# A change to a kernel

A Trainium2 kernel in raw Bass. Each change is traced through the code before it is run; then its result is given, and at the end why.

## The inputs

From the reference program:

~~~python
D_MODEL = 1024
BATCH = 1
SEQ = 1024
DEPTH = 1
DEC_BATCH = 8
DEC_SEQ = 8
PAST_LEN = 8192
PAGE_SIZE = 128
CONV_DIM = D_MODEL // 2
CONV_W = 3
GLA_HEADS = 4
GLA_DK = D_MODEL // 2
GLA_DV = D_MODEL
GLA_HEAD_K = GLA_DK // GLA_HEADS
GLA_HEAD_V = GLA_DV // GLA_HEADS
GLA_GATE_RANK = 16
GLA_GATE_TAU = 16.0
GLA_CHUNK = 16
PEER_HEADS = 8
PEER_NKEYS = 128
PEER_EXPERTS = PEER_NKEYS * PEER_NKEYS
PEER_QDIM = 256
PEER_HALF = PEER_QDIM // 2
PEER_TOPK = 16
PEER_BLOCK = 128
N_MOD = 6
EPS = 1e-6
IN_SIZES = (CONV_DIM, CONV_DIM, CONV_DIM, GLA_DK, GLA_DK, GLA_DV, GLA_DV, D_MODEL, D_MODEL, GLA_GATE_RANK)
W_IN_COLS = sum(IN_SIZES)
kernel_name = "hybrid_conv_gla_peer_decoder_step"
_drawn_inputs = setup_inputs
def setup_inputs(seed: int = 0) -> dict:
    key = jax.random.key(seed)
    ks = jax.random.split(key, 26)
    def nrm(k, shape, scale):
        return jax.random.normal(k, shape, jnp.float32) * scale
    def gain(k, width):
        return 1.0 + nrm(k, (DEPTH, width), 0.05)
    return {
        'x_prompt': nrm(ks[0], (BATCH, SEQ, D_MODEL), 1.0),
        'x_sample': nrm(ks[1], (DEC_BATCH, DEC_SEQ, D_MODEL), 1.0),
        'c_prompt': nrm(ks[2], (BATCH, D_MODEL), 1.0),
        'c_sample': nrm(ks[3], (DEC_BATCH, D_MODEL), 1.0),
        'state_conv': nrm(ks[4], (DEPTH, DEC_BATCH, CONV_W - 1, CONV_DIM), 1.0),
        'state_gla': nrm(ks[5], (DEPTH, DEC_BATCH, GLA_HEADS, GLA_HEAD_K, GLA_HEAD_V), 1.0),
        'norm_mix_pre': gain(ks[6], D_MODEL),
        'norm_mix_post': gain(ks[7], D_MODEL),
        'norm_ffn_pre': gain(ks[8], D_MODEL),
        'norm_ffn_post': gain(ks[9], D_MODEL),
        'w_ada': nrm(ks[10], (DEPTH, D_MODEL, N_MOD * D_MODEL), 0.5 * D_MODEL ** -0.5),
        'b_ada': nrm(ks[11], (DEPTH, N_MOD * D_MODEL), 0.02),
        'w_in': nrm(ks[12], (DEPTH, D_MODEL, W_IN_COLS), D_MODEL ** -0.5),
        'conv_w': nrm(ks[13], (DEPTH, CONV_W, CONV_DIM), CONV_W ** -0.5),
        'conv_b': nrm(ks[14], (DEPTH, CONV_DIM), 0.02),
        'w_alpha': nrm(ks[15], (DEPTH, GLA_GATE_RANK, GLA_DK), GLA_GATE_RANK ** -0.5),
        'b_alpha': nrm(ks[16], (DEPTH, GLA_DK), 0.1),
        'gla_norm_w': gain(ks[17], GLA_DV),
        'w_proj_a': nrm(ks[18], (DEPTH, CONV_DIM, D_MODEL), CONV_DIM ** -0.5),
        'w_proj_b': nrm(ks[19], (DEPTH, GLA_DV, D_MODEL), GLA_DV ** -0.5),
        'w_out': nrm(ks[20], (DEPTH, D_MODEL, D_MODEL), D_MODEL ** -0.5),
        'peer_wq': nrm(ks[21], (DEPTH, D_MODEL, PEER_HEADS * PEER_QDIM), D_MODEL ** -0.5),
        'peer_subkeys': nrm(ks[22], (DEPTH, PEER_HEADS, 2, PEER_NKEYS, PEER_HALF), PEER_HALF ** -0.5),
        'peer_u': nrm(ks[23], (DEPTH, PEER_EXPERTS, D_MODEL), D_MODEL ** -0.5),
        'peer_v': nrm(ks[24], (DEPTH, PEER_EXPERTS, D_MODEL), PEER_HEADS ** -0.5),
    }
def setup_inputs(seed=0):
    import zlib
    import numpy as np
    out = dict(_drawn_inputs(seed))
    spreads = {}
    factors = {'norm_ffn_post': 3.907, 'conv_b': 2.772}
    for name, (base, spread) in spreads.items():
        noise = np.random.default_rng([zlib.crc32(name.encode()), seed]).standard_normal(out[name].shape)
        drawn = base * np.exp(spread * noise) if base else spread * noise
        out[name] = __import__('jax').numpy.asarray(drawn.astype(out[name].dtype))
    for name, factor in factors.items():
        out[name] = (out[name] * factor).astype(out[name].dtype)
    return out
~~~

## The kernel

This version passes the check below. Parts that the changes do not touch are left out, as marked.

~~~python
import numpy as np
import concourse.bass as bass
from concourse import mybir
from concourse.alu_op_type import AluOpType as ALU
from contextlib import ExitStack
F32 = mybir.dt.float32
F32R = mybir.dt.float32r
BF16 = mybir.dt.bfloat16
U32 = mybir.dt.uint32
ACT = mybir.ActivationFunctionType
AX = mybir.AxisListType
P = 128
D = 1024
KD = D // P
SEQ = 1024
NSEQ, LSEQ = 8, 8
T = SEQ + NSEQ * LSEQ
NC = 1 + NSEQ
NT = -(-T // P)
TAIL = T - (NT - 1) * P
NST = NT - 1 + NSEQ
TB = [(0, 384), (384, 384), (768, 320)]
CC = D // 2 // P
CW = 3
H, DK, DV = 4, 128, 256
RANK = 16
# ... lines 27 to 29 left out
HK = PH * TOPK
STRIPS = ((0, 0, 1, 16), (16, 1, 4, 8), (40, 4, 16, 4))
PAIRED = 88
GR = 32
# ... lines 34 to 40 left out
class Steps:
    def __init__(self, eng, sem, base=0):
        self.eng, self.sem, self.base, self.n = eng, sem, base, 0
    def __call__(self, ins, passed=None):
# ... lines 45 to 47 left out
        if passed is not None:
            self.eng.sem_inc(passed, 1)
# ... lines 50 to 55 left out
def chunk_masks():
# ... lines 57 to 59 left out
    for kind, (n, size) in enumerate([(P, P), (TAIL, LSEQ)]):
        ok = (j < n) & (i < n)
        for l in range(LV):
            half = 1 << l
# ... lines 64 to 84 left out
    def sb(self, name, shape, dt=F32, side="left"):
        return self.tensors.enter_context(self.nc.sbuf_tensor(f"{self.name}_{name}", shape, dt, side=side))
# ... lines 87 to 93 left out
    def sem(self, name):
        self.sems.append(self.nc.alloc_semaphore(f"{self.name}_{name}"))
        return self.sems[-1]
# ... lines 97 to 104 left out
        for sem in self.flow.cleared:
            self.nc.release_semaphore(sem)
        for sem in self.sems:
# ... lines 108 to 119 left out
    for bank, (t0, n) in zip(banks, TB):
# ... lines 121 to 126 left out
def split(nc, pool, hi, lo, raw, high, low, count):
    nc.gpsimd.tensor_copy(hi, raw).then_inc(high, 1)
    pool.wait_ge(high, count)
    nc.gpsimd.tensor_tensor(lo, raw, hi.bitcast(F32), ALU.subtract).then_inc(low, 1)
def norm_roots(nc, act, s, banks, root, eps, width=D, base=0):
    for bank, (t0, n) in zip(banks, TB):
        nc.scalar.activation(root[:, t0:t0 + n], bank[:, 0:n], ACT.Ln, bias=eps[:, 0:1],
                             scale=1.0 / width).then_inc(s["logged"], 1)
    act.wait_ge(s["logged"], base + len(TB))
    nc.scalar.activation(root[:, :], root[:, :], ACT.Exp, scale=-0.5).then_inc(s["rooted"], 1)
def norm_sems(sc, tag=""):
    return {n: sc.sem(tag + n) for n in ("squared", "summed", "logged", "rooted")}
def condition_phase(nc, A, G):
    with Scope(nc, "cond") as sc:
        WN, NBUF, CT = 512, 2, P // 4
# ... lines 142 to 148 stand in the diff
        w = sc.sb("w", [P, NBUF, KD, WN])
        c = sc.sb("c", [P, KD, NC])
        silu_c = sc.sb("silu_c", [P, KD, NC])
        rows_mod = sc.sb("rows_mod", [P, 2, WN])
        mod = sc.sb("mod", [P, 2 * KD, NC])
        bias = sc.sb("bias", [P, 2 * KD])
        gains = sc.sb("gains", [P, KD])
        gain = sc.sb("gain", [P, KD, NC])
        sq = sc.sb("sq", [P, 4, T])
        shares = sq[:, 0, :]
# ... lines 159 to 173 stand in the diff
        def _(sp):
            for k in range(KD):
                sp.dma_start(x[:, k, :], A["x"][k]).then_inc(x_in[k], 16)
                if k == 1:
                    for dst, src in ((c, A["cond"]), (folds, A["folds"]), (bias, A["ada_bias"]), (gains, A["gains"])):
# ... lines 179 to 190 stand in the diff
                sp.wait_ge(done, k + 1)
                sp.wait_ge(mapped, 2 * (k + 1))
                for part in PARTS:
                    sp.dma_start(A["h1"][part.index, :, k, 0:part.n], x[:, k, part.first:part.first + part.n]).then_inc(kept, 16)
                for i in range(4, NL):
                    if k == 2 * i - 3:
                        sp.wait_ge(r_out, i + 1)
                        sp.dma_start(A["sums"][i - 4], rows_mod[:, i % 2, :]).then_inc(kept, 16)
            sp.wait_ge(kept, 16 * (1 + NL - 4) + 16 * KD * len(PARTS))
        @block.gpsimd
        def _(pool):
            nc.gpsimd.memset(G["ones"][:, :], 1.0).then_inc(ready, 1)
            nc.gpsimd.memset(quarter[:, :], 1.0 / CT).then_inc(ready, 1)
            nc.gpsimd.memset(G["eps"][:, :], EPS).then_inc(ready, 1)
            nc.gpsimd.memset(G["one"][:, :], 1.0).then_inc(ready, 1)
            nc.gpsimd.memset(G["ident"][:, :], 0.0).then_inc(ready, 1)
            pool.wait_ge(ready, 5)
            nc.gpsimd.affine_select(out=G["ident"][:, :], in_=G["ident"][:, :], compare_op=ALU.not_equal,
# ... lines 209 to 216 stand in the diff
        @block.scalar
        def _(act):
            def put_rows(i):
# ... lines 220 to 226 stand in the diff
                    act.wait_ge(ns["summed"], 1)
                nc.scalar.activation(sq[:, k % 4, :], x[:, k, :], ACT.Square).then_inc(ns["squared"], 1)
            act.wait_ge(small_in, 64)
            nc.scalar.activation(silu_c[:], c[:], ACT.Sigmoid).then_inc(sig, 1)
# ... lines 231 to 233 left out
            for b, (t0, m) in enumerate(TB):
                nc.scalar.activation(shares[:, t0:t0 + m], PS[:, 4 + b, 0:m], ACT.Copy).then_inc(shared, 1)
# ... lines 236 to 238 left out
            for b, (t0, m) in enumerate(TB):
                nc.scalar.activation(root[:, t0:t0 + m], PS[:, 4 + b, 0:m], ACT.Ln, bias=G["eps"][:, 0:1],
                                     scale=1.0 / D).then_inc(ns["logged"], 1)
            put_rows(1)
            act.wait_ge(ns["logged"], len(TB))
            nc.scalar.activation(root[:, :], root[:, :], ACT.Exp, scale=-0.5).then_inc(ns["rooted"], 1)
            for k in range(KD):
                act.wait_ge(normed, k + 1)
                for a, b in ((0, EARLY), (LATE, T)):
                    nc.scalar.activation(x[:, k, a:b], tmp[:, k % 2, a:b], ACT.Identity, bias=shift[:, k, 0:1],
                                         scale=gain[:, k, 0:1]).then_inc(mapped, 1)
                act.wait_ge(mapped, 2 * (k + 1))
                act.wait_ge(done, k + 1)
                nc.scalar.activation(h_hi[:, k, :], x[:, k, :], ACT.Copy).then_inc(high, 1)
                if k in ROWS_AT:
                    put_rows(ROWS_AT[k])
        @block.tensor
# ... lines 256 to 274 stand in the diff
                pe.wait_ge(ns["squared"], 4 * half + 4)
                for b, (t0, m) in enumerate(TB):
                    for j in range(4):
                        last = nc.tensor.matmul(PS[j * CT:(j + 1) * CT, 4 + b, 0:m], G["ones"][:, 0:CT], sq[:, j, t0:t0 + m],
                                                start=(half == 0), stop=(half == 1), skip_group_check=True)
# ... lines 280 to 284 left out
            product(0)
            pe.wait_ge(shared, len(TB))
            for b, (t0, m) in enumerate(TB):
                last = nc.tensor.matmul(PS[:, 4 + b, 0:m], quarter[:, :], shares[:, t0:t0 + m], start=True, stop=True)
            last.then_inc(folded, 1)
            product(1)
# ... lines 291 to 313 stand in the diff
            nc.vector.memset(cond_cols[:], 0.0).then_inc(cleared, 1)
            nc.vector.memset(low[:, :], 1.0).then_inc(cleared, 1)
            dve.wait_ge(cleared, 2)
            dve.wait_ge(sig, 1)
            nc.vector.tensor_tensor(cond_cols[:, :, 0:NC], silu_c[:], c[:], ALU.mult).then_inc(silu, 1)
            dve.wait_ge(small_in, 64)
            def modulation(i):
# ... lines 321 to 327 stand in the diff
                ks = slice(half * NF, (half + 1) * NF)
                dve.wait_ge(mod_out, 2 * half + 2)
                step(nc.vector.scalar_tensor_tensor(out=gain[:, ks, :], in0=mod[:, KD + half * NF:KD + (half + 1) * NF, :], scalar=1.0,
                                                    in1=gains[:, ks][:, :, None].broadcast_to([P, NF, NC]), op0=ALU.add, op1=ALU.mult))
            def modulate(k):
                if k >= 2:
                    dve.wait_ge(mapped, 2 * (k - 1))
                    dve.wait_ge(done, k - 1)
# ... lines 336 to 340 left out
                nc.vector.tensor_tensor(otail, tail, per_sequence(shift[:, k, 1:NC]), ALU.add).then_inc(done, 1)
# ... lines 342 to 347 left out
            dve.wait_ge(ns["rooted"], 1)
            for k in range(KD):
                modulate(k)
                if k:
                    lows(k - 1)
                if 2 <= k < 4:
                    modulation(k)
# ... lines 355 to 371 stand in the diff
        g_hi, g_lo = sc.sb("g_hi", [P, NT, DK], F32R), sc.sb("g_lo", [P, NT, DK], F32R)
        soft = sc.sb("soft", [P, NT, DK])
        r = sc.sb("r", [P, 2, T])
        o = sc.sb("o", [P, 2, T])
# ... lines 376 to 378 left out
        least = r[:].rearrange("p e t -> p (e t)")[:, 0:NT * DK].rearrange("p (t d) -> p t d", d=DK)
# ... lines 380 to 382 left out
        S = sc.sb("S", [P, DV])
# ... lines 384 to 391 left out
        kTs = E[0:TAIL, 1, 0:NSEQ, :]
        sg = v[:].rearrange("p t e -> p (t e)")[:, 0:2 * T].rearrange("p (e t) -> p e t", e=2)
        flat = soft[:].rearrange("p t d -> p (t d)")[:, 0:T]
# ... lines 395 to 401 stand in the diff
        bank = lambda b: PS[:, b]
        tiles = [(t, rows(t), 0 if t < NT - 1 else 1) for t in range(NT)]
        assert NT % 2
        PIECES = [(e, t0, n) for e in range(2) for t0, n in TB]
# ... lines 406 to 411 left out
        def _(sp):
            sp.sem_inc(M["st_free"], 1)
            sp.sem_inc(M["o_free"], 1)
            def bring(i, b):
                sp.dma_start(w[:, b % 2], A["w_heads"][i, b]).then_inc(w_in[b % 2], 16)
# ... lines 417 to 421 left out
            for b in range(2, NW):
                sp.wait_ge(M["low_part"], b - 1)
# ... lines 424 to 427 left out
            def put(i):
# ... lines 429 to 432 left out
                sp.sem_inc(M["st_free"], 1)
# ... lines 434 to 436 left out
            with sp.Fori(1, H) as i:
                for b in range(2):
                    sp.wait_ge(M["low_part"], NW * i + b - 1)
                    bring(i, b)
                states(i - 1)
                for b in range(2, 4):
                    sp.wait_ge(M["low_part"], NW * i + b - 1)
                    bring(i, b)
                put(i - 1)
                for b in range(4, NW):
                    sp.wait_ge(M["low_part"], NW * i + b - 1)
                    bring(i, b)
                sp.wait_ge(M["ob_saved"], 16 * len(PARTS) * i)
                sp.sem_inc(M["o_free"], 1)
            states(H - 1)
            put(H - 1)
            sp.wait_ge(M["ob_saved"], 16 * len(PARTS) * H)
        @block.gpsimd
        def _(pool):
            def halves(i, b, ahead=0):
# ... lines 457 to 461 left out
                else:
                    pool.wait_ge((M["q_mm"], M["k_mm"])[b - 4], 3 * i + 3)
                pool.sem_inc(M["passed"], 1)
                hi, lo = (v_hi, v_lo) if 2 <= b < 4 else (qk_hi, qk_lo)
                split(nc, pool, hi[:, b % 2], lo[:, b % 2], w[:, b % 2], M["high"], M["low_part"], NW * i + NW * ahead + b + 1)
            pool.sem_inc(M["high"], 2)
            pool.sem_inc(M["low_part"], 2)
# ... lines 469 to 476 left out
        def _(pe):
            pe.sem_inc(M["r_mm"], 6)
            pe.sem_inc(M["v_mm"], NT)
            def query(a, b):
                for s in range(a, b):
                    p, kk = divmod(s, KD)
                    t0, size = TB[p]
                    hi, lo = h_hi[:, kk, t0:t0 + size], h_lo[:, kk, t0:t0 + size]
                    nc.tensor.matmul(PS[:, p, 0:size], qk_hi[:, 0, kk, :], hi, start=(kk == 0), stop=False)
                    nc.tensor.matmul(PS[:, p, 0:size], qk_hi[:, 0, kk, :], lo, start=False, stop=False)
                    last = nc.tensor.matmul(PS[:, p, 0:size], qk_lo[:, 0, kk, :], hi, start=False, stop=(kk == KD - 1))
                    if kk == KD - 1:
                        last.then_inc(M["q_mm"], 1)
            def head(i, following):
# ... lines 491 to 496 stand in the diff
                for t, n, _ in tiles:
                    last = nc.tensor.matmul(PS[:, t // 4, t % 4 * DK:(t % 4 + 1) * DK],
                                            low[:, col(t):col(t) + P], w_alpha[:, bass.ds(i * DK, DK)],
                                            start=True, stop=True)
                last.then_inc(M["z_mm"], 1)
                pe.wait_ge(M["low_part"], NW * i + 4)
# ... lines 503 to 515 left out
                def fill(j, first=0, end=KD):
                    for s in range(filled[j] + first, min(filled[j] + end, filled[j + 1])):
                        p, kk = divmod(s, KD)
                        e, t0, size = PIECES[p]
                        if kk == 0:
                            if t0 == 0:
                                pe.wait_ge(M["low_part"], NW * i + 5 + e)
                            pe.wait_ge(M["r_out"], 6 * i + p + 1)
# ... lines 524 to 538 left out
                def results(t, n, kind):
# ... lines 540 to 548 left out
                    for e in range(2):
                        last = nc.tensor.matmul(PS[:, 6, e * P:e * P + n], v[0:n, t, e * P:(e + 1) * P],
                                                sT[0:n, 0:n], start=(t == 0 and e == 0), stop=True,
                                                skip_group_check=True)
# ... lines 553 to 564 left out
                for t, n, kind in tiles:
                    Q, K = Q2[t % 2], K2[t % 2]
                    if following and t == NT - 1:
                        pe.wait_ge(M["e_exp"], NT * i + NT)
                        pe.wait_ge(M["low_part"], NW * i + NW + 1)
# ... lines 570 to 573 left out
                    nc.tensor.transpose(PS[:, 5, 0:DK], K[:, LV, :], G["ident"][:, :]).then_inc(M["t_mm"], 1)
                    if t >= 1:
                        pe.wait_ge(M["masked"], NT * i + t)
# ... lines 577 to 604 left out
                pe.wait_ge(M["masked"], NT * i + NT)
                for s in range(NSEQ):
                    if following:
                        query(4 + 2 * s, 6 + 2 * s)
# ... lines 609 to 613 left out
                if following:
                    query(4 + 2 * NSEQ, 3 * KD)
                pe.wait_ge(M["sq_ready"], i + 1)
                pe.wait_ge(M["st_out"], NST * (i + 1))
                for b, (t0, n) in enumerate(TB):
                    for e, src in enumerate((q, k)):
# ... lines 620 to 627 stand in the diff
        @block.scalar
        def _(act):
            act.sem_inc(M["rooted"], 1)
            act.sem_inc(M["r_out"], 1)
            act.wait_ge(M["small_in"], 112)
            nc.scalar.activation(sums[:], E[:, 0], ACT.Copy).then_inc(M["masks_set"], 1)
            nc.scalar.activation(sums_s[:], E[0:TAIL, 1, :, 0:TAIL], ACT.Copy).then_inc(M["masks_set"], 1)
            act.wait_ge(M["masks_set"], 2)
            with act.Fori(0, H) as i:
                for b, (t0, n) in enumerate(TB):
                    act.wait_ge(M["q_mm"], 3 * i + 1 + b)
                    nc.scalar.activation(q[:, t0:t0 + n], PS[:, b, 0:n], ACT.Copy,
                                         scale=float(DK) ** -0.5).then_inc(M["q_out"], 1)
# ... lines 641 to 644 left out
                nc.scalar.activation(soft[0:TAIL, NT - 1, :], PS[0:TAIL, 2, 0:DK], ACT.Abs).then_inc(M["z_abs"], 1)
# ... lines 646 to 650 left out
                for t, n, _ in tiles:
                    act.wait_ge(M["v_mm"], NT * i + t + 1 + NT)
                    nc.scalar.activation(v[0:n, t, :], PS[0:n, 3 + t % 3, 0:DV], ACT.Copy).then_inc(M["v_out"], 1)
                    if t == 3:
                        act.wait_ge(M["g_ready"], 4 * i + 2)
                        nc.scalar.activation(g_hi[:, 0:NT - 1, :], soft[:, 0:NT - 1, :], ACT.Copy).then_inc(M["g_high"], 1)
                        nc.scalar.activation(g_hi[0:TAIL, NT - 1, :], soft[0:TAIL, NT - 1, :],
                                             ACT.Copy).then_inc(M["g_high"], 1)
                def emptied(j):
                    for p in range(filled[j] // KD, filled[j + 1] // KD):
                        e, t0, size = PIECES[p]
                        act.wait_ge(M["r_mm"], 6 * i + p + 1 + 6)
                        nc.scalar.activation(r[:, e, t0:t0 + size], r_bank(p), ACT.Copy).then_inc(M["r_out"], 1)
# ... lines 664 to 670 left out
                def output(t, n, kind):
# ... lines 672 to 674 left out
                    nc.scalar.activation(o[:, :, col(t):col(t) + n],
                                         PS[:, 6, 0:2 * P].rearrange("p (e i) -> p e i", e=2)[:, :, 0:n],
                                         ACT.Copy).then_inc(M["o_out"], 1)
# ... lines 678 to 680 left out
                for t, n, kind in tiles:
# ... lines 682 to 686 left out
                    nc.scalar.activation(kT[0:n, :], PS[0:n, 5, 0:DK], ACT.Copy).then_inc(M["t_out"], 1)
# ... lines 688 to 694 left out
                act.wait_ge(M["sums"], i + 1)
                norm_roots(nc, act, {"logged": M["logged"], "rooted": M["rooted"]}, [bank(5), bank(6), bank(7)], flat,
                           G["eps"], DV, 3 * i)
                act.wait_ge(M["st_mm"], NST * (i + 1))
# ... lines 699 to 704 stand in the diff
                step = Steps(dve, M["own"], OWN * i)
                for b, (t0, n) in enumerate(TB):
                    dve.wait_ge(M["k_mm"], 3 * i + 1 + b)
                    nc.vector.tensor_copy(k[:, t0:t0 + n], PS[:, 3 + b, 0:n]).then_inc(M["k_out"], 1)
                dve.wait_ge(M["z_mm"], i + 1)
                full = PS[:, 0:2, :].rearrange("p b (t d) -> p (b t) d", d=DK)
                nc.vector.tensor_scalar(least[:, 0:NT - 1, :], full, 0.0, 1.0 / TAU, ALU.min, ALU.mult).then_inc(M["z_min"], 1)
                nc.vector.tensor_scalar(least[0:TAIL, NT - 1, :], PS[0:TAIL, 2, 0:DK], 0.0, 1.0 / TAU,
# ... lines 713 to 717 left out
                for gg, low_z, _, _ in parts:
                    nc.vector.scalar_tensor_tensor(out=gg, in0=gg, scalar=-1.0 / TAU, in1=low_z, op0=ALU.mult,
                                                   op1=ALU.add).then_inc(M["g_ready"], 1)
                dve.wait_ge(M["g_high"], 2 * i + 2)
# ... lines 722 to 737 left out
                def state(t, n, kind):
# ... lines 739 to 741 left out
                    else:
                        dve.wait_ge(M["st_out"], NST * i + t)
                        nc.vector.scalar_tensor_tensor(out=S[:, :], in0=S[:, :], scalar=decayed[:, t % 4:t % 4 + 1],
                                                       in1=ST, op0=ALU.mult,
                                                       op1=ALU.add).then_inc(M["st_out"], 1)
# ... lines 747 to 749 left out
                for t, n, kind in tiles:
# ... lines 751 to 753 left out
                    nc.vector.tensor_tensor(prod[0:n, :, 0:n],
                                            PS[0:n, 3:5, :].rearrange("p b (l i) -> p (b l) i", i=P)[:, :, 0:n],
                                            PAIRS[kind][0:n, :, 0:n], ALU.mult).then_inc(M["masked"], 1)
                    dve.wait_ge(M["masked"], NT * i + t + 1)
                    for d, width in enumerate((4, 2)):
                        nc.vector.tensor_tensor(prod[0:n, 0:width, 0:n], prod[0:n, 0:width, 0:n], prod[0:n, width:2 * width, 0:n],
                                                ALU.add).then_inc(M["halved"], 1)
                        dve.wait_ge(M["halved"], 2 * (NT * i + t) + d + 1)
                    if t >= 1:
                        dve.wait_ge(M["o_mm"], NT * i + t)
                    nc.vector.tensor_tensor(sT[0:n, 0:n], prod[0:n, 0, 0:n], prod[0:n, 1, 0:n], ALU.add).then_inc(M["s_red"], 1)
# ... lines 765 to 773 left out
                for s in range(NSEQ):
                    dve.wait_ge(M["st_mm"], NST * i + NT + s)
                    nc.vector.scalar_tensor_tensor(out=Ss[:, s, :], in0=Ss[:, s, :],
                                                   scalar=Et[:, LV, (s + 1) * LSEQ - 1:(s + 1) * LSEQ],
                                                   in1=ST if s % 2 else PS[:, 4, 0:DV], op0=ALU.mult,
                                                   op1=ALU.add).then_inc(M["st_out"], 1)
                dve.wait_ge(M["rooted"], i + 2)
# ... lines 781 to 791 left out
FRONT = 4
# ... lines 793 to 803 left out
class Stream:
    def __init__(self, sc, sources, raws=2, pairs=4):
        self.sources, self.raws, self.pairs = sources, raws, pairs
        self.raw = sc.sb("w", [P, raws, KD, P])
        self.hi, self.lo = sc.sb("w_hi", [P, pairs, KD, P], F32R), sc.sb("w_lo", [P, pairs, KD, P], F32R)
        self.landed = [sc.sem(f"w_in{b}") for b in range(raws)]
        self.high, self.low, self.used = sc.sem("w_high"), sc.sem("w_low"), sc.sem("w_used")
    def bring(self, sp, i):
        if i < len(self.sources):
            if i >= self.raws:
                sp.wait_ge(self.low, i - self.raws + 1)
            src = self.sources[i]
            sp.dma_start(self.raw[:, i % self.raws, 0:src.shape[1]], src).then_inc(self.landed[i % self.raws], 16)
    def make_high(self, nc, act, i):
        if i < len(self.sources):
# ... lines 819 to 822 left out
            nc.scalar.activation(self.hi[:, i % self.pairs, 0:nk], self.raw[:, i % self.raws, 0:nk], ACT.Copy).then_inc(self.high, 1)
    def make_low(self, nc, pool, i):
        if i < len(self.sources):
            nk = self.sources[i].shape[1]
            pool.wait_ge(self.high, i + 1)
            nc.gpsimd.tensor_tensor(self.lo[:, i % self.pairs, 0:nk], self.raw[:, i % self.raws, 0:nk],
                                    self.hi[:, i % self.pairs, 0:nk].bitcast(F32), ALU.subtract).then_inc(self.low, 1)
    def start(self, nc, sp=None, act=None, pool=None):
# ... lines 831 to 837 left out
    def product(self, nc, pe, i, out, x, between):
        nk = self.sources[i].shape[1]
        w_hi, w_lo = self.hi[:, i % self.pairs], self.lo[:, i % self.pairs]
        pe.wait_ge(self.low, i + 1)
        for k in range(nk):
            pe.wait_ge(x.low, x.lows(k))
            nc.tensor.matmul(out, w_hi[:, k, :], x.hi[:, k, :], start=(k == 0), stop=False)
            nc.tensor.matmul(out, w_hi[:, k, :], x.lo[:, k, :], start=False, stop=False)
            last = nc.tensor.matmul(out, w_lo[:, k, :], x.hi[:, k, :], start=False, stop=(k == nk - 1))
            if k == nk - 1:
                last.then_inc(self.used, 1)
            between(k + 1, nk)
class Halves:
    def __init__(self, sc, tag, chunks, n, group, source=None, twin=None, landed=None):
        self.groups, self.group, self.source = chunks // group, group, source
        self.raw, self.lo = twin or sc.twin(f"{tag}_in", [P, chunks, n])
        self.hi = sc.sb(f"{tag}_hi", [P, chunks, n], F32R)
        self.landed = landed or ([sc.sem(f"{tag}_in{g}") for g in range(self.groups)] if source else None)
        self.high, self.low = sc.sem(f"{tag}_high"), sc.sem(f"{tag}_low")
# ... lines 857 to 863 left out
    def make_high(self, nc, act, only=None):
# ... lines 865 to 868 left out
    def make_low(self, nc, dve, only=None):
# ... lines 870 to 877 left out
        self.nc, self.A, self.G, self.PS = nc, A, G, G["PS"]
# ... lines 879 to 887 left out
        self.M = {n: sc.sem(n) for n in names}
# ... lines 889 to 896 left out
        self.before = [next(n for n, k in enumerate(self.tokens) if k[0] == u) for u in range(NT)] + [T]
# ... lines 898 to 906 left out
    def steps(self, engine, upto, end=T):
# ... lines 908 to 923 left out
        nc, M, PS = self.nc, self.M, self.PS
# ... lines 925 to 943 left out
        nc, M, PS = self.nc, self.M, self.PS
# ... lines 945 to 958 left out
        nc, M = self.nc, self.M
# ... lines 960 to 978 left out
        nc, M, PS = self.nc, self.M, self.PS
# ... lines 980 to 1010 left out
        nc, M, A = self.nc, self.M, self.A
        for n in self.steps("sp", upto):
# ... lines 1013 to 1035 left out
class Modulation:
    AT = (8, 12, 17, 22, 29, 33)
    LINES = ((GATE1, 0.0), (SHIFT2, 0.0), (GAIN2, 1.0))
    def __init__(self, nc, A, G, gat, sc):
        self.nc, self.A, self.G, self.PS = nc, A, G, G["PS"]
        WN = 512
# ... lines 1042 to 1047 left out
        self.folds = gat.y[:, KD * P // 4:KD * P // 4 + NC]
# ... lines 1049 to 1078 left out
    def product(self, pe, s):
        CT = P // 4
        for c in self.here(s):
            if c == 0:
                pe.wait_ge(self.cols_in, 32)
            if c < 2:
                continue
            b = (c - 2) % 4
            pe.wait_ge(self.w_in[b], 16 * ((c - 2) // 4) + 16)
            if c >= 4:
                pe.wait_ge(self.rows_out, c - 3)
            for k in range(KD):
                j = k % 4
                last = self.nc.tensor.matmul(self.PS[j * CT:(j + 1) * CT, c % 2, :], self.cols[:, k, :], self.w[b][:, k, :],
                                             start=(k < 4), stop=(k >= 4), skip_group_check=True)
            last.then_inc(self.used, 1)
        for c in self.here(s - 1):
            if c < 2:
                pe.wait_ge(self.rows_in[c], 16)
            else:
                pe.wait_ge(self.rows_out, c - 1)
            if c >= 2:
                pe.wait_ge(self.added, c - 1)
            self.nc.tensor.matmul(self.PS[0:NC, 2 + c % 2, :], self.folds, self.rows[c % 2],
                                  start=True, stop=True).then_inc(self.folded, 1)
# ... lines 1104 to 1121 left out
class LastGate:
    AT = (4, 9, 14, 19)
    WN = 256
    def __init__(self, nc, A, G, sc, later):
        self.nc, self.A, self.PS, self.later, WN = nc, A, G["PS"], later, self.WN
# ... lines 1127 to 1132 left out
    def fetch(self, sp, s):
        for r in self.here(s + 3):
            half = slice(r % 2 * self.WN, (r % 2 + 1) * self.WN)
# ... lines 1136 to 1146 left out
    def product(self, pe, s):
        CT = P // 4
        for r in self.here(s):
            pe.wait_ge(self.w_in, 16 * r + 16)
            if r:
                pe.wait_ge(self.rowed, r)
            for k in range(KD):
                j = k % 4
                last = self.nc.tensor.matmul(self.PS[j * CT:(j + 1) * CT, FRONT + 1, 0:self.WN], self.later.cols[:, k, :], self.w[:, k, :],
                                             start=(k < 4), stop=(k >= 4), skip_group_check=True)
            last.then_inc(self.used, 1)
        for r in self.here(s - 1):
            pe.wait_ge(self.rowed, r + 1)
            if r:
                pe.wait_ge(self.added, r)
            self.nc.tensor.matmul(self.PS[0:NC, FRONT + 2, 0:self.WN], self.later.folds, self.row[:, :],
                                  start=True, stop=True).then_inc(self.folded, 1)
# ... lines 1164 to 1180 left out
        self.nc, self.A, self.G, self.gat, self.x2, self.junk = nc, A, G, gat, x2, junk
        self.ss, self.root = work[:, 0:2], work[:, 2:4]
        self.squared, self.logged, self.rooted, self.scaled, self.done = (
            sc.sem(f"fin_{q}") for q in "squared logged rooted scaled done".split())
# ... lines 1185 to 1218 left out
        self.lo, self.hi, self.steps = lo, hi, steps
# ... lines 1220 to 1232 left out
        PS = G["PS"]
# ... lines 1234 to 1243 left out
        bank = lambda j: PS[:, FRONT + j % 4, 0:n]
# ... lines 1245 to 1354 left out
def merge_phase(nc, A, G, part, gat, w, w0, a_in, gates, later, lo, hi):
    with Phase(nc, f"merge{part.index}", G["flow"]) as sc:
        n, PS = part.n, G["PS"]
# ... lines 1358 to 1361 left out
        part_out, done = sc.sem("part_out"), sc.sem("done")
        block = sc.block()
        bank = lambda j: PS[:, FRONT + j % 4, 0:n]
# ... lines 1365 to 1419 left out
def out_phase(nc, A, G, part, gat, w, w0, merged, m_rows, brought, lo, hi):
    with Phase(nc, f"out{part.index}", G["flow"]) as sc:
        n, PS = part.n, G["PS"]
# ... lines 1423 to 1429 left out
        bank = lambda j: PS[0:part.rows[j % nt], FRONT + j % 4, 0:WC]
# ... lines 1431 to 1455 left out
        def _(pe):
            gat.spread(pe, turns.before())
            for j in range(NJ):
# ... lines 1459 to 1464 left out
                for k in range(KD):
                    pe.wait_ge(x.low, x.lows(k))
                    w_hi, w_lo = w.hi[:, at:at + 2, k, :], w.lo[:, at:at + 2, k, :]
# ... lines 1468 to 1494 left out
def norm_phase(nc, A, G, part, gat, m_rows, brought, junk, work, ended, h, lo, hi):
    with Phase(nc, f"norm{part.index}", G["flow"]) as sc:
        PS, nt = G["PS"], len(part.tiles)
        R = part.rows
# ... lines 1499 to 1503 left out
        row_mm, squared, logged, rooted, gated, x2_done, gained, h2_done, t_mm, high = (sc.sem(q) for q in (
# ... lines 1505 to 1573 left out
        turned = lambda i, e: PS[:, FRONT + e, :].rearrange("p (k t) -> p k t", k=4)[:, :, 0:R[i]]
# ... lines 1575 to 1648 left out
        n, PS = part.n, G["PS"]
# ... lines 1650 to 1778 left out
        self.hi, self.lo = sc.sb("h_hi", [P, KD, n], F32R), sc.sb("h_lo", [P, KD, n], F32R)
        self.low, self.tiles = sc.sem("low"), tiles
    def lows(self, k):
        return 2 * self.tiles
def pick_phase(nc, A, G, part, gat, best, place, ended, later, following, brought, lo, hi):
    with Phase(nc, f"pick{part.index}", G["flow"]) as sc:
        PS, nt = G["PS"], len(part.tiles)
# ... lines 1786 to 1788 left out
        half = [sc.sb(f"half{q}", [P, HK], U32) for q in range(2)]
# ... lines 1790 to 1794 left out
        route = sc.sb("route", [P, 3, HK])
        pair = sc.sb("pair", [P, 2, P])
        diff, total = sc.sb("diff", [P, PH, TOPK]), sc.sb("total", [P, PH])
        own, d_out, e_out, r_mm, r_out, d_set = (sc.sem(q) for q in "own d_out e_out r_mm r_out d_set".split())
# ... lines 1799 to 1852 left out
                        last = nc.tensor.transpose(PS[:, FRONT, e * P:(e + 1) * P], route[:, e, :], G["ident"][:, :])
# ... lines 1854 to 1873 left out
        def _(dve):
# ... lines 1875 to 1941 left out
            for j in range(NJ):
# ... lines 1943 to 1954 left out
                if q == 1 and i:
                    dve.wait_ge(r_out, 2 * i)
                    nc.vector.scalar_tensor_tensor(out=gat.idx[:, (u0 + i - 1) % gat.NIDX, :], in0=pair[:, 0, :], scalar=float(NK), in1=pair[:, 1, :],
                                                   op0=ALU.mult, op1=ALU.add).then_inc(gat.M["idx_set"], 1)
            assert step.n == OPS * nt
def last_phase(nc, A, G, gat):
    with Scope(nc, "fin") as sc:
# ... lines 1962 to 1964 left out
        gain_in, y_in, kept = (sc.sem(q) for q in "gain_in y_in kept".split())
# ... lines 1966 to 2019 left out
def prepare_phase(nc, A, gat):
    with Scope(nc, "ready") as sc:
# ... lines 2022 to 2029 left out
        def _(act):
            act.wait_ge(gat.M["sel_in"], 16)
            nc.scalar.activation(gat.sel[:], gat.sel_in[:], ACT.Copy).then_inc(gat.M["ready"], 1)
SHARES = (94, 50, 38, 42, 90, 100)
def hybrid_decoder(nc, A):
    with Scope(nc, "all") as top:
        G = {"PS": top.ps("PS", [P, 8, 512])}
        for name, shape in (("ones", [P, P]), ("ident", [P, P]), ("iota", [P, NK]), ("eps", [P, 1]), ("one", [P, 1]),
                            ("carry", [P, CC, CW - 1])):
            G[name] = top.sb(name, shape)
# ... lines 2040 to 2046 stand in the diff
            heads_phase(nc, A, G)
        with Scope(nc, "peer") as peer:
            gat = Gather(nc, A, G, peer)
            prepare_phase(nc, A, gat)
            with Phase(nc, "flow") as flow:
# ... lines 2052 to 2060 left out
                w0, lo, done = 0, 0, 0
# ... lines 2062 to 2111 left out
def arrange(i):
# ... lines 2113 to 2115 left out
    part = [i["w_in"][0][:, a:b] for a, b in zip(cuts[:-1], cuts[1:])]
# ... lines 2117 to 2119 left out
    seq_rows = (np.arange(TAIL)[:, None] // LSEQ == np.arange(NSEQ)[None, :]).astype(np.float32)
    sel = (np.arange(3 * GR)[:, None] % GR == np.arange(GR)[None, :]).astype(np.float32)
    line_pick = np.zeros((GR, P + TAIL), np.float32)
    line_pick[0, 0:P] = 1
    line_pick[1 + np.arange(TAIL) // LSEQ, P + np.arange(TAIL)] = 1
    a = {
        "x": np.concatenate([x[:, t * P:t * P + rows(t)] for t in ORDER], 1).reshape(KD, P, T),
        "cond": chunked(np.concatenate([i["c_prompt"], i["c_sample"]])).transpose(0, 2, 1),
        "ada_bias": chunked(i["b_ada"][0][0:2 * D]),
        "gains": chunked(i["norm_mix_pre"].reshape(D)),
        "ada_rows": i["b_ada"][0][2 * D:].reshape(8, 512),
# ... lines 2131 to 2138 stand in the diff
        "state": i["state_gla"][0].transpose(1, 2, 0, 3),
        "conv_w": chunked(i["conv_w"][0]), "conv_b": chunked(i["conv_b"][0]),
        "conv_state": chunked(i["state_conv"][0]).transpose(0, 3, 1, 2),
        "w_conv": np.stack([cg, hin, bg], 1),
        "w_gate_ab": np.stack([ga, gb], 1),
        "w_proj_a": blocks_of(i["w_proj_a"][0]), "w_proj_b": blocks_of(i["w_proj_b"][0]),
        "w_out": blocks_of(i["w_out"][0]), "w_query": blocks_of(i["peer_wq"][0]),
        "subkeys": i["peer_subkeys"][0].reshape(2 * PH, NK, P).transpose(2, 0, 1),
        "uv": np.concatenate([i["peer_u"][0], i["peer_v"][0]], 1),
        "sel": sel, "line_pick": np.tile(line_pick, (4, 1)), "folds": np.tile(np.eye(P // 4, NC, dtype=np.float32), (4, 1)),
        "x_rows": np.stack([np.pad(x.T[t * P:(t + 1) * P], ((0, P - rows(t)), (0, 0))) for t in ORDER]),
# ... lines 2150 to 2160 left out
    arrays, A = {}, {}
    for name, a in arrange(inputs).items():
        arrays[f"in_{name}"] = a
        A[name] = nc.dram_tensor(f"in_{name}", a.shape, F32, kind="ExternalInput").ap()
    for name, shape in _OUTS.items():
        A[name] = nc.dram_tensor(name, shape, F32, kind="ExternalOutput").ap()
    for name, shape in _SCRATCH.items():
        A[name] = nc.dram_tensor(f"scratch_{name}", shape, BF16 if name == "pieces" else F32, kind="Internal").ap()
# ... lines 2169 to 2179 left out
~~~

## The check

Each version is built for the chip and then run in the instruction-level simulator with its race detector on. The run must end, and the outputs must be finite and agree with the reference within bounds. A version can fail by a data race, a semaphore race, a deadlock, NaN or inf, wrong values, a read of memory that it has not written, or a refusal by the build. The simulator fills memory that was never written with NaN and refuses most reads of bytes that still belong to an earlier tile.

## Change 1, to the kernel above

~~~diff
--- before.py
+++ after.py
@@ -142,7 +142,7 @@
         CHUNKS = (0, 2, 1, 3, 4, 5)
         NL = len(CHUNKS)
         NF = WN // P
-        ROWS_AT = {0: 2, 1: 3, 4: 4, 6: 5}
+        ROWS_AT = {0: 2, 2: 3, 5: 4, 7: 5}
         h_hi, h_lo, low, heads_w, w_hi, w_lo = (G[n] for n in "h_hi h_lo low heads_w w01_hi w01_lo".split())
         cond_cols, folds = sc.sb("cond_cols", [P, KD, CT]), sc.sb("folds", [P, NC])
         x = sc.sb("x", [P, KD, T])
@@ -159,15 +159,16 @@
         quarter = sc.sb("quarter", [P, P])
         root = sc.sb("root", [P, T])
         tmp = sc.sb("tmp", [P, 2, T])
-        w_low = sc.sb("w_low", [P, KD, RANK])
-        lw_hi, lw_lo = sc.sb("lw_hi", [P, KD, RANK], F32R), sc.sb("lw_lo", [P, KD, RANK], F32R)
+        w_low = sc.sb("w_low", [P, KD, GR])
         shift = mod[:, 0:KD, :]
         small_in, low_in, w_in = sc.sem("small_in"), sc.sem("low_in"), [sc.sem(f"w_in{b}") for b in range(NBUF)]
         sig, silu, w_used, r_out, t_mm, mod_out, own, ready, done, high, low_done, cleared, normed, mapped, shared, folded, kept = (sc.sem(n) for n in (
             "sig silu w_used r_out t_mm mod_out own ready done high low_done cleared normed mapped shared folded kept").split())
-        lw_high, lw_low, w_high, w_split, low_mm, low_out = (sc.sem(n) for n in "lw_high lw_low w_high w_split low_mm low_out".split())
+        w_high, w_split = (sc.sem(n) for n in "w_high w_split".split())
         ns = norm_sems(sc)
         PS = G["PS"]
+        chunk = PS[:, 7, 0:WN]
+        turned = PS[:, 3, 0:NF * NC]
         x_in = [sc.sem(f"x_in{k}") for k in range(KD)]
         block = sc.block()
         @block.sync
@@ -179,12 +180,13 @@
                         sp.dma_start(dst[:], src).then_inc(small_in, 16)
             sp.dma_start(w[:, 0], A["w_ada"][CHUNKS[0]]).then_inc(w_in[0], 16)
             sp.dma_start(w_low[:], A["w_low"]).then_inc(low_in, 16)
-            for b in range(2):
-                sp.dma_start(heads_w[:, b], A["w_heads"][0, b]).then_inc(G["heads_w_in"][b], 16)
+            sp.dma_start(heads_w[:, 0], A["w_heads"][0, 0]).then_inc(G["heads_w_in"][0], 16)
             sp.dma_start(w[:, 1], A["w_ada"][CHUNKS[1]]).then_inc(w_in[1], 16)
             for i in range(2, NL):
                 sp.wait_ge(w_used, i - 1)
                 sp.dma_start(w[:, i % 2], A["w_ada"][CHUNKS[i]]).then_inc(w_in[i % 2], 16)
+                if i == 3:
+                    sp.dma_start(heads_w[:, 1], A["w_heads"][0, 1]).then_inc(G["heads_w_in"][1], 16)
             sp.wait_ge(silu, 1)
             sp.dma_start(A["cond_cols"], cond_cols[:]).then_inc(kept, 16)
             for k in range(KD):
@@ -209,8 +211,6 @@
                                     fill=1.0, base=0, pattern=[[-1, P]], channel_multiplier=1).then_inc(ready, 1)
             nc.gpsimd.iota(G["iota"][:, :], [[1, P]], base=0, channel_multiplier=0,
                            allow_small_or_imprecise_dtypes=True).then_inc(ready, 1)
-            pool.wait_ge(low_in, 16)
-            split(nc, pool, lw_hi[:], lw_lo[:], w_low[:], lw_high, lw_low, 1)
             for b in range(2):
                 pool.wait_ge(G["heads_w_in"][b], 16)
                 split(nc, pool, w_hi[:, b], w_lo[:, b], heads_w[:, b], w_high, w_split, b + 1)
@@ -220,7 +220,7 @@
                 act.wait_ge(w_used, i + 1)
                 if i >= 2:
                     act.wait_ge(t_mm, i - 1)
-                nc.scalar.activation(rows_mod[:, i % 2, :], PS[:, i % 2, 0:WN], ACT.Copy).then_inc(r_out, 1)
+                nc.scalar.activation(rows_mod[:, i % 2, :], chunk, ACT.Copy).then_inc(r_out, 1)
             def squares(k):
                 act.wait_ge(x_in[k], 16)
                 if k >= 4:
@@ -256,19 +256,19 @@
         def _(pe):
             def product(i):
                 pe.wait_ge(w_in[i % 2], 16 * (i // 2) + 16)
-                if i >= 2:
-                    pe.wait_ge(r_out, i - 1)
+                if i:
+                    pe.wait_ge(r_out, i)
                 for k in range(KD):
                     j = k % 4
-                    last = nc.tensor.matmul(PS[j * CT:(j + 1) * CT, i % 2, 0:WN], cond_cols[:, k, :], w[:, i % 2, k, :],
+                    last = nc.tensor.matmul(chunk[j * CT:(j + 1) * CT, :], cond_cols[:, k, :], w[:, i % 2, k, :],
                                             start=(k < 4), stop=(k >= 4), skip_group_check=True)
                 last.then_inc(w_used, 1)
             def transposes(i):
                 pe.wait_ge(r_out, i + 1)
-                if i >= 2:
-                    pe.wait_ge(mod_out, i - 1)
+                if i:
+                    pe.wait_ge(mod_out, i)
                 for f in range(NF):
-                    last = nc.tensor.matmul(PS[:, 2 + i % 2, f * NC:(f + 1) * NC], rows_mod[:, i % 2, f * P:(f + 1) * P], folds[:, :],
+                    last = nc.tensor.matmul(turned[:, f * NC:(f + 1) * NC], rows_mod[:, i % 2, f * P:(f + 1) * P], folds[:, :],
                                             start=True, stop=True)
                 last.then_inc(t_mm, 1)
             def sums(half):
@@ -291,23 +291,34 @@
             transposes(0)
             transposes(1)
             product(2)
-            product(3)
             transposes(2)
-            transposes(3)
-            pe.wait_ge(lw_low, 1)
+            pe.wait_ge(low_in, 16)
             pe.wait_ge(ns["logged"], len(TB))
+            pe.wait_ge(w_split, 1)
+            def decays(half):
+                pe.wait_ge(mapped, 8 * half + 8)
+                pe.wait_ge(done, 4 * half + 4)
+                for b, (t0, n) in enumerate(TB):
+                    for j in range(4):
+                        nc.tensor.matmul(PS[j * GR:(j + 1) * GR, 4 + b, 0:n], w_low[:, 4 * half + j, :], x[:, 4 * half + j, t0:t0 + n],
+                                         start=(half == 0), stop=(half == 1), skip_group_check=True)
             for k in range(KD):
+                if k == 1:
+                    product(3)
+                if k == 2:
+                    transposes(3)
+                if k == KD - 1:
+                    decays(1)
                 pe.wait_ge(low_done, k + 1)
                 for b, (t0, n) in enumerate(TB):
                     hi, lo = h_hi[:, k, t0:t0 + n], h_lo[:, k, t0:t0 + n]
-                    out = PS[0:RANK, 4 + b, 0:n]
-                    nc.tensor.matmul(out, lw_hi[:, k, :], hi, start=(k == 0), stop=False)
-                    nc.tensor.matmul(out, lw_hi[:, k, :], lo, start=False, stop=False)
-                    last = nc.tensor.matmul(out, lw_lo[:, k, :], hi, start=False, stop=(k == KD - 1))
-                if k == KD - 1:
-                    last.then_inc(low_mm, 1)
-                if k in (2, 4):
-                    product(k // 2 + 3)
+                    nc.tensor.matmul(PS[:, b, 0:n], w_hi[:, 0, k, :], hi, start=(k == 0), stop=False, skip_group_check=True)
+                    nc.tensor.matmul(PS[:, b, 0:n], w_hi[:, 0, k, :], lo, start=False, stop=False, skip_group_check=True)
+                    nc.tensor.matmul(PS[:, b, 0:n], w_lo[:, 0, k, :], hi, start=False, stop=(k == KD - 1), skip_group_check=True)
+                if k == 3:
+                    decays(0)
+                if k in (4, 6):
+                    product(k // 2 + 2)
         @block.vector
         def _(dve):
             step = Steps(dve, own)
@@ -321,7 +332,7 @@
                 n = CHUNKS[i]
                 dve.wait_ge(t_mm, i + 1)
                 nc.vector.tensor_tensor(mod[:, n * NF:(n + 1) * NF, :],
-                                        PS[:, 2 + i % 2, 0:NF * NC].rearrange("p (b c) -> p b c", c=NC),
+                                        turned.rearrange("p (b c) -> p b c", c=NC),
                                         bias[:, n * NF:(n + 1) * NF][:, :, None].broadcast_to([P, NF, NC]),
                                         ALU.add).then_inc(mod_out, 1)
             def gained(half):
@@ -355,17 +366,13 @@
                 if k == 3:
                     gained(1)
             lows(KD - 1)
-            dve.wait_ge(low_mm, 1)
-            for b, (t0, n) in enumerate(TB):
-                nc.vector.tensor_copy(low[0:RANK, t0:t0 + n], PS[0:RANK, 4 + b, 0:n]).then_inc(low_out, 1)
-            dve.wait_ge(low_out, len(TB))
 def heads_phase(nc, A, G):
     with Scope(nc, "gla") as sc:
         NW = 6
         h_hi, h_lo, PS = G["h_hi"], G["h_lo"], G["PS"]
         low, w, qk_hi, qk_lo = (G[n] for n in "low heads_w w01_hi w01_lo".split())
         v_hi, v_lo = sc.sb("v_hi", [P, 2, KD, P], F32R), sc.sb("v_lo", [P, 2, KD, P], F32R)
-        w_alpha = sc.sb("w_alpha", [RANK + 1, H * DK])
+        w_alpha = sc.sb("w_alpha", [P, H * DK])
         gnorm = sc.sb("gnorm", [P, 2 * H])
         q, k = sc.sb("q", [P, T]), sc.sb("k", [P, T])
         v = sc.sb("v", [P, NT, DV])
@@ -395,7 +402,7 @@
         names = ("small_in q_mm k_mm q_out k_out z_mm z_min z_abs g_ready v_mm v_out r_mm r_out r_sig "
                  "e_mm e_exp qk s_mm s_red t_mm t_out o_mm o_out st_mm st_out kts st_in st_saved st_free "
                  "sq_ready sums own act_own scaled normed o_free ob_saved high low_part passed "
-                 "logged rooted masked halved masks_set g_high").split()
+                 "logged rooted masked halved masks_set g_high low_out").split()
         M = {n: sc.sem(n) for n in names}
         w_in = G["heads_w_in"]
         block = sc.block()
@@ -491,6 +498,8 @@
                 pe.wait_ge(M["low_part"], NW * i + 2)
                 for p, last in enumerate(project3(nc, [bank(3), bank(4), bank(5)], qk_hi[:, 1], qk_lo[:, 1], h_hi, h_lo, KD)):
                     last.then_inc(M["k_mm"], 1)
+                    if p == 0:
+                        pe.wait_ge(M["low_out"], len(TB))
                     if p == 1:
                         pe.wait_ge(M["rooted"], i + 1)
                 pe.wait_ge(M["q_out"], 3 * i + 3)
@@ -620,8 +629,7 @@
                         last = nc.tensor.matmul(PS[:, 5 + b, 0:n], G["ones"][:, :], src[:, t0:t0 + n],
                                                 start=(e == 0), stop=(e == 1))
                 last.then_inc(M["sums"], 1)
-            pe.wait_ge(M["low_part"], 1)
-            query(0, 3 * KD)
+            pe.sem_inc(M["q_mm"], 3)
             with pe.Fori(0, H - 1) as i:
                 head(i, True)
             head(H - 1, False)
@@ -699,6 +707,8 @@
                 nc.scalar.activation(sg, r[:], ACT.Sigmoid).then_inc(M["r_sig"], 1)
         @block.vector
         def _(dve):
+            for b, (t0, n) in enumerate(TB):
+                nc.vector.tensor_scalar(low[:, t0:t0 + n], PS[:, 4 + b, 0:n], G["ident"][:, RANK:RANK + 1], None, ALU.add).then_inc(M["low_out"], 1)
             dve.wait_ge(M["small_in"], 112)
             OWN = 4
             with dve.Fori(0, H) as i:
@@ -2040,7 +2050,7 @@
         G["m_mm"] = top.sem("m_mm")
         with Scope(nc, "stream") as route:
             G["h_hi"], G["h_lo"] = route.sb("h_hi", [P, KD, T], F32R), route.sb("h_lo", [P, KD, T], F32R)
-            G["low"], G["heads_w"] = route.sb("low", [RANK + 1, NT * P]), route.sb("heads_w", [P, 2, KD, P])
+            G["low"], G["heads_w"] = route.sb("low", [P, NT * P]), route.sb("heads_w", [P, 2, KD, P])
             G["w01_hi"], G["w01_lo"] = route.sb("w01_hi", [P, 2, KD, P], F32R), route.sb("w01_lo", [P, 2, KD, P], F32R)
             G["heads_w_in"] = [route.sem(f"heads_w_in{b}") for b in range(2)]
             condition_phase(nc, A, G)
@@ -2131,8 +2141,9 @@
         "gain_rows": np.concatenate([i["norm_mix_post"].reshape(D), np.ones(D, np.float32), i["norm_ffn_pre"].reshape(D),
                                      i["norm_ffn_post"].reshape(D)]).reshape(8, 512),
         "w_ada": i["w_ada"][0].reshape(KD, P, 12, 512).transpose(2, 1, 0, 3),
-        "w_low": part[9].reshape(KD, P, RANK).transpose(1, 0, 2),
-        "w_alpha": np.concatenate([i["w_alpha"][0], i["b_alpha"]]),
+        "w_low": np.pad(part[9].reshape(KD, P, RANK).transpose(1, 0, 2), ((0, 0), (0, 0), (0, GR - RANK))),
+        "w_alpha": np.concatenate([np.pad(np.concatenate([i["w_alpha"][0], i["b_alpha"] if j == 0 else np.zeros_like(i["b_alpha"])]),
+                                          ((0, GR - RANK - 1), (0, 0))) for j in range(4)]),
         "gla_norm": chunked(i["gla_norm_w"][0]),
         "seq_rows": seq_rows, "mask_sums": sums, "mask_pairs": pairs,
         "w_heads": np.stack([q, k, v[0::2], v[1::2], r[0::2], r[1::2]], 1),
~~~

### Trace

1. The diff, hunk by hunk.
   - `ROWS_AT` becomes {0:2, 2:3, 5:4, 7:5}.
   - `w_low` grows to [P, KD, 32]. `lw_hi` and `lw_lo` go, with four semaphores. `chunk` is PSUM bank 7 and `turned` is bank 3.
   - On SP, the `heads_w[:, 1]` load moves after load i == 3.
   - On Pool, the low-weight split and its `low_in` wait go.
   - `put_rows` reads `chunk`. `product` and `transposes` become single-buffered, waiting on `r_out` i and `mod_out` i.
   - The PE loop gains `decays` (banks 4-6, four quadrants) and the first head's query (banks 0-2).
   - `modulation` reads `turned`. The closing DVE copy of `low` goes.
   - In heads, `w_alpha` and `low` take 128 partitions. There is a new `low_out`, a PE wait after p == 0, `q_mm` raised by 3 in place of `query`, and a DVE `tensor_scalar` filling `low`.
   - The host arrays `w_low` and `w_alpha` are padded.

2. Space. `w_low` goes from 512 to 1024 bytes per partition, and two 512-byte tensors leave, so cond shrinks. A tensor with 17 partitions already reserves its bytes on all 128, so `low` and `w_alpha` add nothing. Semaphores: four fewer in cond, one more in heads.

3. Single-buffered bank 7. `product(i)` waits `r_out` >= i, so `put_rows(i-1)` has finished reading. `put_rows(i)` waits `w_used` >= i+1, which rides on product i's last matmul. For bank 3, `transposes(i)` waits `mod_out` >= i and `modulation(i)` waits `t_mm` >= i+1. Each bank therefore alternates strictly between writer and reader.

4. Can the single buffering deadlock at the start?
   - `product(1)` needs `put_rows(0)`. Its call is in left-out lines, but it must precede the printed `put_rows(1)`, and it needs only `product(0)`. PE then gives `folded` before waiting in `product(1)`.
   - ACT reaches `put_rows(1)` after the Ln calls, and `w_used` 2 comes from `product(1)`.
   - `transposes(1)` needs `mod_out` 1. `modulation(0)` needs `t_mm` 1, given by `transposes(0)`. The loop calls only modulations 2 and 3, so 0 and 1 fall in the left-out lines 342-347, ahead of `rooted`.
   - `product(2)` has `r_out` 2. `transposes(2)` needs `r_out` 3, which ACT gives after its k = 0. That trip depends on `normed` 1 and `done` 1 from `modulate(0)`, which need no further PE work. No cycle up to here.

5. Middle of the loop.
   - PE k = 0 waits `low_done` 1, from `lows(0)` after `modulate(1)`.
   - k = 1: `product(3)` has `r_out` 3. Its load waited `w_used` 2.
   - `low_done` 2 comes from `lows(1)`, which DVE issues before `modulation(2)`; that one has `t_mm` 3 already.
   - k = 2: `transposes(3)` needs `mod_out` 3 and `r_out` 4. ACT's `put_rows(3)` follows its k = 2 and needs `w_used` 4 and `t_mm` 2, both present.
   - DVE at k = 3 then runs `modulation(3)` on `t_mm` 4, and `gained(1)` follows.

6. Late trips.
   - PE k = 4 waits `low_done` 5, then issues `product(4)` with `r_out` 4.
   - `put_rows(4)` after ACT k = 5 needs `w_used` 5 and `t_mm` 3. `lows(4)`, which releases `product(4)`, needs only `high` 5 and `mapped` 8, so it precedes that stop.
   - `product(5)` after PE k = 6 needs `low_done` 7, hence `high` 7 from ACT k = 6, past `put_rows(4)`. It needs `r_out` 5 too.
   - At k = 7 `decays(1)` waits `mapped` 16 and `done` 8, both given before ACT's `put_rows(5)`, which needs `w_used` 6.
   - SP waits `r_out` 5 at k = 5 and 6 at k = 7, matching `ROWS_AT` exactly. The cond phase ends.

7. Does `decays` read finished `x`? Half 0 needs chunks 0-3: `mapped` 8 (two per chunk) and `done` 4. Half 1 needs 16 and 8. `w_low` has `low_in` 16 on PE itself. SP's `h1` stores only read `x`.

8. PSUM accumulation of `decays`. Outputs of 32 partitions at 0, 32, 64 and 96 each start in their own quadrant. As the Trainium skill states, a first matmul clears its bank over only the quadrants it writes. Half 1 therefore adds to half 0, and between them banks 4-6 see no other write: the query uses 0-2, `product` 7, `transposes` 3. Earlier ACT reads of banks 4-6 end at `logged` 3, which PE waits for.

9. The query in cond. Banks 0-2 start at k = 0 and stop at k = 7, with the same three hi/lo products as the old one. The weights have `w_split` >= 1, raised by the lo subtraction that itself waited for hi. `h_lo` has `low_done` k+1. `put_rows` and `modulation` no longer touch banks 0-2.

10. The last cond matmuls raise no semaphore, and heads uses `pe.sem_inc(M["q_mm"], 3)`. The Trainium skill warns that a sequencer increment may fire before an earlier matmul finishes. Is anything else ordering them? A block ends between the two, with the scope change. The Pool split of `heads_w[:, 1]` had no closing wait in its block before either (printed lines run straight to `@block.scalar`), and heads announces it by `pool.sem_inc(M["low_part"], 2)`. PE reads that data in the passing version, so the block boundary must complete engine work. Its exact form is not printed; this is the riskiest handover.

11. Counts on `q_mm`. ACT in head 0 waits 1, 2, 3, met by the increment of 3. The three query increments in a following head make 6, as before. Pool's overwrite of `qk_hi[0]` waits 3i+3 = 3, and its reader is in the finished phase.

12. DVE reads of banks 4-6 against PE in heads. `project3` fills bank 3 first; after p == 0 PE waits `low_out` 3 before bank 4. The existing p == 1 wait already relies on that order of issue. ACT meanwhile reads banks 0-2. The z matmul, the first reader of `low`, comes later on PE. `low_out` is never reset, so later heads pass at once.

13. Legality of the new `tensor_scalar`: one PSUM input, a [P, 1] fp32 SBUF scalar, fp32 SBUF output. `G["ident"]` was built in cond. Columns 1088-1151 of `low` keep the 1.0 of the memset, now over 128 partitions; those columns are not read.

14. Values. `low` row 32j + r holds a quarter sum, and `w_alpha` repeats its 16 rows in each 32-row block, so K = 128 adds the quarters. Column 16 of the identity puts 1 only on partition 16, where block 0 has `b_alpha`; blocks 1-3 have zeros. Padded `w_low` columns give 0. Shapes: 16 + 1 + 15 = 32, times 4 = 128. The `w_alpha` load line is left out; a whole-tensor load matches. Plain fp32 operands keep precision.

15. Weighing. Every wait chain closes, banks are disjoint or handed over, and the algebra holds. The riskiest access is ACT's read of banks 0-2 in heads, ordered by the block boundary that the unwaited Pool split already depended on. The forecast is a pass.

Verdict before the run: it passes the check (chance of passing: 85 in 100).

### Result

The version passed the check. It also gave the right result on a Trainium2 chip.

## Why change 1 passed

A near version failed with a data race:

~~~text
PsumBankConflict: PSUM bank conflict (core 0): PE WRITE(all_PS) and the earlier Activation READ(all_PS) both use PSUM bank 4, partitions 0-31, and nothing orders them: the earlier instruction is Activation instruction #14 and engine PE is only synchronized with Activation instructions through #13.
Prior Instruction I-176 : ACT Activation wait:S[cond_folded]>=1 out=[dt.float32@cond_root_set:[[1088, 128], [1, 384]]] in=[dt.float32@all_PS_set+2048:[[4096, 128], [1, 384]], dt.float32@all_eps_set:[[1, 128], [1, 1]], 0.0009765625, 0] func=ActivationFunctionType.Ln  update:S[cond_logged]++1
[cut]
~~~

From that version to this one (the hunks that bear on the fault; one other is left out):

~~~diff
--- before.py
+++ after.py
@@ -168,6 +168,6 @@
         ns = norm_sems(sc)
         PS = G["PS"]
-        chunk = lambda i: PS[:, (3, 7)[i % 2], 0:WN]
-        turned = lambda i: PS[:, 4 + i % 2, 448:448 + NF * NC]
+        chunk = PS[:, 7, 0:WN]
+        turned = PS[:, 3, 0:NF * NC]
         x_in = [sc.sem(f"x_in{k}") for k in range(KD)]
         block = sc.block()
@@ -257,18 +257,18 @@
             def product(i):
                 pe.wait_ge(w_in[i % 2], 16 * (i // 2) + 16)
-                if i >= 2:
-                    pe.wait_ge(r_out, i - 1)
+                if i:
+                    pe.wait_ge(r_out, i)
                 for k in range(KD):
                     j = k % 4
-                    last = nc.tensor.matmul(chunk(i)[j * CT:(j + 1) * CT, :], cond_cols[:, k, :], w[:, i % 2, k, :],
+                    last = nc.tensor.matmul(chunk[j * CT:(j + 1) * CT, :], cond_cols[:, k, :], w[:, i % 2, k, :],
                                             start=(k < 4), stop=(k >= 4), skip_group_check=True)
                 last.then_inc(w_used, 1)
             def transposes(i):
                 pe.wait_ge(r_out, i + 1)
-                if i >= 2:
-                    pe.wait_ge(mod_out, i - 1)
+                if i:
+                    pe.wait_ge(mod_out, i)
                 for f in range(NF):
-                    last = nc.tensor.matmul(turned(i)[:, f * NC:(f + 1) * NC], rows_mod[:, i % 2, f * P:(f + 1) * P], folds[:, :],
-                                            start=True, stop=True, skip_group_check=True)
+                    last = nc.tensor.matmul(turned[:, f * NC:(f + 1) * NC], rows_mod[:, i % 2, f * P:(f + 1) * P], folds[:, :],
+                                            start=True, stop=True)
                 last.then_inc(t_mm, 1)
             def sums(half):
@@ -333,5 +333,5 @@
                 dve.wait_ge(t_mm, i + 1)
                 nc.vector.tensor_tensor(mod[:, n * NF:(n + 1) * NF, :],
-                                        turned(i).rearrange("p (b c) -> p b c", c=NC),
+                                        turned.rearrange("p (b c) -> p b c", c=NC),
                                         bias[:, n * NF:(n + 1) * NF][:, :, None].broadcast_to([P, NF, NC]),
                                         ALU.add).then_inc(mod_out, 1)
~~~

The change moves much new PE work into PSUM: `decays` takes banks 4-6, the first query takes banks 0-2, so the modulation work must live elsewhere. The passing version gives it `chunk = PS[:, 7, 0:WN]` and `turned = PS[:, 3, 0:NF * NC]`, one bank each, and pays with strict alternation: `if i: pe.wait_ge(r_out, i)` and `if i: pe.wait_ge(mod_out, i)`.

The near version kept two buffers by putting `turned(i)` in columns 448 on of banks 4 and 5. Those columns are free of the sums (at most 384 wide), but the message shows a conflict is judged by bank and partitions: a PE write into bank 4 met the ACT `Ln` read of bank 4, columns 0-383, I-176. PE was synchronized with ACT only through #13, the instruction before it. The PE instruction is not named; likely it is the first matmul of `transposes(0)`, which waits `r_out` 1 and nothing on `logged`. The Trainium skill says the same of the chip: disjoint columns of one bank and quadrant still collide.

With `turned` in bank 3, PE next writes banks 4-6 in `decays`, after `pe.wait_ge(ns["logged"], len(TB))`, which covers all three Ln reads.

The trace in hindsight. The forecast was right. Steps 3 and 8 decided it: bank 3 alternates on `mod_out` and `t_mm`, and banks 4-6 are untouched between the Ln reads and `decays`, which follows `logged` 3.

Step 12's "ACT meanwhile reads banks 0-2" speaks of the handover at the start of head 0, and holds there; ACT's `norm_roots` reads banks 5-7 later in the head.

Step 10 rested on the block boundary, whose form is not printed, and step 4 placed `put_rows(0)` and modulations 0 and 1 in left-out lines. The simulator pass settles both for its checker, as no race or deadlock was reported; the right result on a chip is one good run, not proof of ordering.

To carry over. When a change relocates a small PSUM result to spare columns of a bank that another engine still reads, check order by bank and partition quadrant, not by column; a bank of its own, written by matmuls of one row tile, needs waits only against its own reader.
